# A change to a kernel

A Trainium2 kernel in Tile for eight cores. Each change is traced through the code before it is run; then its result is given, and at the end why.

## The inputs

From the reference program:

~~~python
D_MODEL = 1024
BATCH = 1
SEQ = 256
DEPTH = 2
N_EVEN = (DEPTH + 1) // 2
N_ODD = DEPTH // 2
EPS = 1e-6
GRID_W = 64
MEM_LEN = 256
MEM_HEADS = 4
MEM_HEAD_DIM = 64
MEM_WIDTH = MEM_HEADS * MEM_HEAD_DIM
NA_HEADS = 12
NA_HEAD_DIM = 64
NA_WIDTH = NA_HEADS * NA_HEAD_DIM
NA_WIN_ROWS = 8
NA_WIN_COLS = 16
NA_QBLOCK = 16
NA_BAND = 32
GLA_HEADS = 4
GLA_DK = 96
GLA_DV = 192
GLA_KW = GLA_HEADS * GLA_DK
GLA_VW = GLA_HEADS * GLA_DV
GLA_GATE_RANK = 16
GLA_GATE_NORM = 16.0
GLA_CHUNK = 64
D_FF = 2816
N_EXPERTS = 8
TOP_K = 2
D_FF_EXPERT = 3584
MOE_BLOCK = 256
MIX_WIDTH = NA_WIDTH + MEM_WIDTH
EVEN_IN = 3 * NA_WIDTH + MEM_WIDTH
ODD_IN = 2 * GLA_KW + 2 * GLA_VW + 2 * GLA_GATE_RANK + MEM_WIDTH
kernel_name = "hybrid_natten_gla_moe_encoder"
_drawn_inputs = setup_float32
def setup_float32(seed: int = 0) -> dict:
    key = jax.random.key(0)
    ks = iter(jax.random.split(key, 32))
    D = D_MODEL
    def nrm(shape, scale):
        return scale * jax.random.normal(next(ks), shape, jnp.float32)
    def gain(shape):
        return 1.0 + nrm(shape, 0.02)
    return {
        "x": nrm((BATCH, SEQ, D), 1.0),
        "mem": nrm((BATCH, MEM_LEN, D), 1.0),
        "even_norm1": gain((N_EVEN, D)),
        "even_w_in": nrm((N_EVEN, D, EVEN_IN), D ** -0.5),
        "even_rpb": nrm((N_EVEN, NA_HEADS, 2 * NA_WIN_ROWS - 1, 2 * NA_WIN_COLS - 1), 0.2),
        "even_w_out": nrm((N_EVEN, MIX_WIDTH, D), MIX_WIDTH ** -0.5),
        "even_norm2": gain((N_EVEN, D)),
        "even_w_gate": nrm((N_EVEN, D, D_FF), D ** -0.5),
        "even_w_up": nrm((N_EVEN, D, D_FF), D ** -0.5),
        "even_w_down": nrm((N_EVEN, D_FF, D), D_FF ** -0.5),
        "odd_norm1": gain((N_ODD, D)),
        "odd_w_in": nrm((N_ODD, D, ODD_IN), D ** -0.5),
        "odd_w_gk_fwd": nrm((N_ODD, GLA_GATE_RANK, GLA_KW), GLA_GATE_RANK ** -0.5),
        "odd_b_gk_fwd": nrm((N_ODD, GLA_KW), 0.1),
        "odd_w_gk_bwd": nrm((N_ODD, GLA_GATE_RANK, GLA_KW), GLA_GATE_RANK ** -0.5),
        "odd_b_gk_bwd": nrm((N_ODD, GLA_KW), 0.1),
        "odd_g_norm": gain((N_ODD, GLA_DV)),
        "odd_w_out": nrm((N_ODD, MIX_WIDTH, D), MIX_WIDTH ** -0.5),
        "odd_norm2": gain((N_ODD, D)),
        "odd_w_router": nrm((N_ODD, D, N_EXPERTS), D ** -0.5),
        "odd_w_gate": nrm((N_ODD, N_EXPERTS, D, D_FF_EXPERT), D ** -0.5),
        "odd_w_up": nrm((N_ODD, N_EXPERTS, D, D_FF_EXPERT), D ** -0.5),
        "odd_w_down": nrm((N_ODD, N_EXPERTS, D_FF_EXPERT, D), D_FF_EXPERT ** -0.5),
        "mem_norm": gain((D,)),
        "w_mem_kv": nrm((D, 2 * MEM_WIDTH), D ** -0.5),
        "final_norm": gain((D,)),
    }
def setup_float32(seed=0):
    import zlib
    import numpy as np
    out = dict(_drawn_inputs(seed))
    spreads = {}
    factors = {'even_norm1': 2.964,
     'odd_b_gk_fwd': 17.678,
     'mem_norm': 8.0,
     'final_norm': 21.973,
     'even_norm2': 5.982,
     'odd_w_gk_fwd': 7.024,
     'odd_w_gk_bwd': 8.0,
     'odd_b_gk_bwd': 8.0,
     'odd_g_norm': 59.508,
     'odd_norm2': 8.0,
     'odd_norm1': 2.762}
    for name, (base, spread) in spreads.items():
        noise = np.random.default_rng([zlib.crc32(name.encode()), seed]).standard_normal(out[name].shape)
        drawn = base * np.exp(spread * noise) if base else spread * noise
        out[name] = __import__('jax').numpy.asarray(drawn.astype(out[name].dtype))
    for name, factor in factors.items():
        out[name] = (out[name] * factor).astype(out[name].dtype)
    return out
def setup_inputs():
    return {k: jnp.asarray(v).astype(jnp.bfloat16) for k, v in setup_float32(0).items()}
~~~

## The kernel

This version passes the check below. Parts that the changes do not touch are left out, as marked.

~~~python
from concourse import mybir
import concourse.bass as bass
import numpy as np
A = mybir.AluOpType
F = mybir.ActivationFunctionType
AX = mybir.AxisListType
bf = mybir.dt.bfloat16
f32 = mybir.dt.float32
i32 = mybir.dt.int32
hp = mybir.dt.float16
ALL = ("core_a", "core_b", "hbm")
GROUPS = [list(range(8))]
EPS = 1e-6
NB = 88
OVER = 84
def input_shard_spec():
    return {
        "odd_w_gate": (None, ALL, None, None),
        "odd_w_up": (None, ALL, None, None),
        "odd_w_down": (None, ALL, None, None),
        "even_w_gate": (None, None, ALL),
        "even_w_up": (None, None, ALL),
        "even_w_down": (None, ALL, None),
        "even_w_out": (None, None, ALL),
        "odd_w_out": (None, None, ALL),
    }
def _const_table():
# ... lines 28 to 37 left out
    for k, v in parts.items():
        offs[k] = (o, o + v.shape[1])
        o += v.shape[1]
        cols.append(v)
    return np.concatenate(cols, 1).astype(np.float32), offs
def kernel(tc, ins, outs):
    nc = tc.nc
    V, S, T, G, SP = nc.vector, nc.scalar, nc.tensor, nc.gpsimd, nc.sync
# ... lines 46 to 48 left out
    ds = bass.ds
    ET = mybir.EngineType
# ... lines 51 to 53 left out
    with es:
        P = es.enter_context(tc.sbuf_pool(name="persist", bufs=1))
        pp = es.enter_context(tc.psum_pool(name="ps", bufs=1))
        def bank(dt=f32):
            n = 512 if dt == f32 else 1024
            return pp.tile([128, n], dt, name="b", tag="b", bufs=8)
        wg = P.tile([128, 8, 3584], bf, name="wg")
        wu = P.tile([128, 8, 3584], bf, name="wu")
        cst = P.tile([128, table.shape[1]], bf, name="cst")
        tri = P.tile([128, 960], bf, name="tri")
        C = {k: cst[:, a:b] for k, (a, b) in offs.items()}
        C |= dict(below=tri[:, 0:64], fwd=tri[:, 64:192], tf=tri[:, 192:576], tb=tri[:, 576:960])
        rows = P.tile([128, 1], f32, name="rows")
        ident = C["ident"]
        identh = P.tile([128, 128], hp, name="identh")
        idf = P.tile([128, 128], f32, name="idf")
        onesh = P.tile([128, 1], hp, name="onesh")
        ones16 = P.tile([128, 128], bf, name="ones16")
        ones = P.tile([128, 1], bf, name="ones")
        iota = P.tile([128, 256], bf, name="iota")
        epsc = P.tile([128, 1], f32, name="epsc")
# ... lines 75 to 80 left out
        def triangles():
            lo, hi = slice(0, 64), slice(64, 128)
            def put(dst, part, cols, op, val):
                G.tensor_scalar(dst, iota[part, cols], rows[part], val, op0=op, op1=A.mult)
            tf, tb, fwd, below, every = C["tf"], C["tb"], C["fwd"], C["below"], slice(0, 128)
            put(tf[:, 0:128], every, every, A.is_lt, 1 / 16)
            put(tf[:, 256:384], every, every, A.is_ge, 1 / 16)
            put(tb[:, 0:128], every, every, A.is_le, 1 / 16)
            put(tb[:, 256:384], every, every, A.is_gt, 1 / 16)
            for m, v in ((tf[:, 128:256], 0.0), (tb[:, 128:256], 0.0), (fwd, 1.0)):
                G.memset(m, v)
            put(tf[hi, 192:256], hi, hi, A.is_ge, 1 / 16)
            put(tf[lo, 128:192], lo, lo, A.is_lt, -1 / 16)
            put(tb[lo, 128:192], lo, lo, A.is_le, 1 / 16)
            put(tb[hi, 192:256], hi, hi, A.is_gt, -1 / 16)
            for h in (lo, hi):
                put(fwd[h, h], h, h, A.is_ge, 1.0)
                put(below[h], h, h, A.is_lt, 1.0)
        EXP_LN, EXP_TANH = "natural_log_exp_and_others", "exp_and_others"
        def small(n, name, dt=f32):
            return P.tile([128, n], dt, name=name)
        def rsqrt(ss, n, mul, name, keep=False):
            x = small(n, name + "x")
            y = small(n, name + "y")
            V.tensor_scalar(x[:], ss, mul, EPS, op0=A.mult, op1=A.add)
            G.tensor_tensor(y[:], x[:], mhalf[:, 0:n], op=A.pow)
            return x if keep else None, y
        mhalf = small(2, "mhalf")
        G.memset(mhalf[:], -0.5)
        def rsqrt_act(ss, mul, name):
            x, y = small(2, name + "x"), small(2, name + "y")
            S.activation(x[:], ss, F.Ln, bias=epsc[:], scale=mul)
            S.activation(y[:], x[:], F.Exp, scale=-0.5)
            return y
        def exchange(dst, src, pattern, kind="repeat", pre=(), then=()):
            with tc.collective(replica_groups=GROUPS, shared_outs=[dst], sems=1) as cc:
                (recv,) = cc.sems
                shake = next(i for i in reversed(nc.cur_bb.bb.instructions) if "RemoteDMA" in type(i).__name__)
                with tc.issue_after(shake):
                    for d, _ in pre:
                        G.memset(gate_of(d), 0.0)
                inc = cc.remote_dma_broadcast_einops(dst, src, remote_sem=recv, **{kind: pattern})
                for d, _ in then:
                    tc.keep_in_program_order(G.memset(gate_of(d), 0.0))
                cc.wait_inc(recv, inc, acquire=[dst])
            load(pre)
            load(then)
        wgs = ins["odd_w_gate"][0, 0].rearrange("(k p) n -> p k n", p=128)
        wus = ins["odd_w_up"][0, 0].rearrange("(k p) n -> p k n", p=128)
        quarters = []
        for c in range(7):
            for t_, s_ in ((wg, wgs), (wu, wus)):
                for o in (c * 512, c * 512 + 256):
                    quarters += [(t_, s_, o, 0), (t_, s_, o, 4)]
        def gate_of(d):
            return d[0:1, 0, 0:1] if len(d.shape) == 3 else d[0:1, 0:1]
        def take(n):
            items = []
            while n > 0:
                t_, s_, o, k = quarters.pop(0)
                e = 4
                n -= 1
                if k == 0 and n > 0:
                    quarters.pop(0)
                    n -= 1
                    e = 8
                items.append((t_[:, k:k + e, o:o + 256], s_[:, k:k + e, o:o + 256]))
            return items
        def load(items):
            for d, s_ in items:
                SP.dma_start(out=d, in_=s_)
        Ectx = contextlib.ExitStack()
        E = Ectx.enter_context(tc.sbuf_pool(name="early", bufs=1))
        E1ctx = contextlib.ExitStack()
        E1 = E1ctx.enter_context(tc.sbuf_pool(name="stage1", bufs=1))
        ordered.enter_context(tc.manual_schedule(engines={ET.PE, ET.DVE, ET.Activation, ET.SP}))
        x = ins["x"]
        mem = ins["mem"]
        x_sb = E1.tile([128, 2, 1024], bf, name="x_sb")
        SP.dma_start(out=x_sb[:, 0, :], in_=x[0, 0:128, :])
        zz = E1.tile([128, 512], bf, name="zz")
        V.memset(zz[:], 0.0)
        SP.dma_start(out=x_sb[:, 1, :], in_=x[0, 128:256, :])
        SP.dma_start(out=cst[:], in_=ctab[:, :])
        mem_sb = E1.tile([128, 2, 1024], bf, name="mem_sb")
        pid = SP.partition_id()
        jj = SP.snap(pid // 2)
        hf = SP.snap(pid % 2)
        pidv = V.partition_id()
        hfv = V.snap(pidv % 2)
        pidp = T.partition_id()
        hfp = T.snap(pidp % 2)
        graw = E1.tile([40, 128], bf, name="graw")
        S.dma_start(out=graw[0:8, :], in_=ins["even_norm1"][0].rearrange("(k p) -> k p", p=128))
        S.preload_act_table_set(EXP_LN)
        S.dma_start(out=graw[32:40, :], in_=ins["mem_norm"].rearrange("(k p) -> k p", p=128))
        for i, n in enumerate(["even_norm2", "odd_norm1", "odd_norm2"]):
            S.dma_start(out=graw[8 + i * 8:16 + i * 8, :], in_=ins[n][0].rearrange("(k p) -> k p", p=128))
        wkv = E1.tile([128, 8, 128], bf, name="wkv")
        wmv = ins["w_mem_kv"].rearrange("(k p) n -> p k n", p=128)
        w1 = wu[:, :, 2752:3584]
        win = ins["even_w_in"][0].rearrange("(k p) n -> p k n", p=128)
        SP.dma_start(out=w1[:, :, 0:256], in_=win[:, :, ds(jj * 192, 256)])
        SP.dma_start(out=w1[:, :, 256:512], in_=win[:, :, ds(jj * 192 + 768, 256)])
        for t in range(2):
            SP.dma_start(out=mem_sb[:, t, :], in_=mem[0, t * 128:(t + 1) * 128, :])
        SP.dma_start(out=w1[:, :, 768:832], in_=win[:, :, ds(jj * 64 + 2304, 64)])
        rawb = E1.tile([128, 3, 157], bf, name="rawb")
        bias = E1.tile([128, 3, 4, 64], bf, name="bias")
        rpb = ins["even_rpb"]
        pidg = G.partition_id()
        jjg, hfg = G.snap(pidg // 2), G.snap(pidg % 2)
        for qr in range(2):
            off = (jjg * 45 + 7 - hfg * 2 - qr) * 31 - 48
            G.dma_start(out=rawb[qr * 64:(qr + 1) * 64], in_=bass.AP(rpb, off, [[1, 64], [465, 3], [1, 157]]))
        SP.dma_start(out=wkv[:, :, 0:64], in_=wmv[:, :, ds(jj * 64, 64)])
        SP.dma_start(out=wkv[:, :, 64:128], in_=wmv[:, :, ds(jj * 64 + 256, 64)])
        SP.dma_start(out=w1[:, :, 512:768], in_=win[:, :, ds(jj * 192 + 1536, 256)])
        wo1 = E.tile([128, 4, 2, 128], bf, name="wo1")
        w_o = ins["even_w_out"][0]
        SP.dma_start(out=wo1[:, :, 0, :], in_=w_o[0:768, :].rearrange("(j r) n -> r j n", j=4)[0:128])
        SP.dma_start(out=wo1[0:64, :, 1, :], in_=w_o[0:768, :].rearrange("(j r) n -> r j n", j=4)[128:192])
        SP.dma_start(out=wo1[64:128, :, 1, :], in_=w_o[768:1024, :].rearrange("(j r) n -> r j n", j=4))
        wgu = E.tile([128, 8, 704], bf, name="wgu")
        SP.dma_start(out=wgu[:, :, 0:352], in_=ins["even_w_gate"][0].rearrange("(k p) n -> p k n", p=128))
        SP.dma_start(out=wgu[:, :, 352:704], in_=ins["even_w_up"][0].rearrange("(k p) n -> p k n", p=128))
        wd = E.tile([128, 3, 1024], bf, name="wd")
        wdv = ins["even_w_down"][0]
        down_loads = []
        for i in range(3):
            n = 96 if i == 2 else 128
            down_loads.append((wd[0:n, i, :], wdv[i * 128:i * 128 + n, :]))
        load(take(4))
        wi = E.tile([128, 8, 640], bf, name="wi")
        woin = ins["odd_w_in"][0].rearrange("(k p) n -> p k n", p=128)
        odd0_loads = [(wi[:, :, 96:128], woin[:, :, 2304:2336]), (wi[:, :, 0:96], woin[:, :, ds(jj * 96 + 384, 96)])]
        def load_odd1():
            SP.dma_start(out=wi[:, :, 128:224], in_=woin[:, :, ds(jj * 96, 96)])
            SP.dma_start(out=wi[:, :, 224:288], in_=woin[:, :, ds(jj * 64 + 2336, 64)])
            SP.dma_start(out=wi[:, :, 288:384], in_=woin[:, :, ds(pid * 96 + 1536, 96)])
            SP.dma_start(out=wi[:, :, 384:640], in_=woin[:, :, ds(jj * 192 + 768, 256)])
        wgk = E.tile([128, 192], bf, name="wgk")
        G.memset(wgk[96:128, :], 0.0)
        triangles()
        bgk = E.tile([128, 192], bf, name="bgk")
        gnb = E.tile([128, 96], bf, name="gnb")
        wo2 = E.tile([128, 8, 128], bf, name="wo2")
        w_o2 = ins["odd_w_out"][0]
        wr = P.tile([128, 8], bf, name="wr")
        g4own = P.tile([128, 1], bf, name="g4own")
        gfin = P.tile([128, 128], bf, name="gfin")
        def load_odd2():
            SP.dma_start(out=wgk[96:112, 0:96], in_=ins["odd_w_gk_fwd"][0][:, ds(jj * 96, 96)])
            SP.dma_start(out=wgk[112:128, 96:192], in_=ins["odd_w_gk_bwd"][0][:, ds(jj * 96, 96)])
            SP.dma_start(out=bgk[:, 0:96], in_=ins["odd_b_gk_fwd"][0, ds(jj * 96, 96)].partition_broadcast(128))
            SP.dma_start(out=bgk[:, 96:192], in_=ins["odd_b_gk_bwd"][0, ds(jj * 96, 96)].partition_broadcast(128))
            SP.dma_start(out=gnb[:], in_=ins["odd_g_norm"][0, ds(hf * 96, 96)].partition_broadcast(128))
            SP.dma_start(out=wo2[0:96], in_=w_o2[0:768, :].rearrange("(r p) n -> p r n", p=96))
            SP.dma_start(out=wo2[96:128], in_=w_o2[768:1024, :].rearrange("(r p) n -> p r n", p=32))
            SP.dma_start(out=wr[:], in_=ins["odd_w_router"][0][ds(pid * 128, 128), :])
            SP.dma_start(out=g4own[:], in_=ins["odd_norm2"][0, ds(pid * 128, 128)].unsqueeze(1))
            SP.dma_start(out=gfin[:], in_=ins["final_norm"][ds(pid * 128, 128)].partition_broadcast(128))
        def warm(n, src=tri, b=None):
            b = b or bank()
            for _ in range(n):
                T.matmul(b[:], src[:, 0:128], src[:, 0:512], start=True, stop=True)
        warm(8, zz)
        pg = bank(bf)
        gT = P.tile([128, 40], f32, name="gT")
        T.transpose(pg[:, 0:40], graw[:], ident[0:40, 0:40])
        sx, smm = small(2, "sx"), small(2, "smm")
        ux = E1.tile([128, 2, 1024], hp, name="ux")
        um = E1.tile([128, 2, 1024], hp, name="um")
        S.activation(ux[:, 0, :], x_sb[:, 0, :], F.Square, accum_out=sx[:, 0:1])
        V.tensor_copy(identh[:], ident)
        V.scalar_tensor_tensor(ux[:, 1, :], x_sb[:, 1, :], 1.0, x_sb[:, 1, :], op0=A.mult, op1=A.mult, accum_out=sx[:, 1:2])
        rx = rsqrt_act(sx[:], 1.0 / 1024, "rx")
        for t in range(2):
            V.tensor_scalar(ux[:, t, :], x_sb[:, t, :], rx[:, t:t + 1], None, op0=A.mult)
        V.tensor_copy(gT[:], pg[:, 0:40])
        def transposed(u, gcol, name):
            uT = E1.tile([128, 8, 256], hp, name=name)
            for g in range(4):
                b = bank(hp)
                for t in range(2):
                    for k in range(2):
                        o = k * 256 + t * 128
                        T.transpose(b[:, o:o + 128], u[:, t, (2 * g + k) * 128:(2 * g + k + 1) * 128], identh[:])
                if g % 2 == 0:
                    V.tensor_tensor(uT[:, 2 * g:2 * g + 2, :], b[:, 0:512].rearrange("p (k f) -> p k f", k=2),
                                    gT[:, gcol + 2 * g:gcol + 2 * g + 2].unsqueeze(2).to_broadcast([128, 2, 256]), op=A.mult)
                else:
                    for k in range(2):
                        S.activation(uT[:, 2 * g + k, :], b[:, k * 256:(k + 1) * 256], F.Copy, scale=gT[:, gcol + 2 * g + k:gcol + 2 * g + k + 1])
            return uT
        uT = transposed(ux, 0, "uT")
        warm(5, zz)
        S.activation(um[:, 0, :], mem_sb[:, 0, :], F.Square, accum_out=smm[:, 0:1])
        qT = E1.tile([128, 3, 128], hp, name="qT")
        kT = E1.tile([128, 2, 256], hp, name="kT")
        v1 = E1.tile([128, 2, 192], hp, name="v1")
        kmT = P.tile([64, 256], hp, name="kmT")
        vm = P.tile([128, 2, 64], hp, name="vm")
        vmo = P.tile([128, 2, 32], hp, name="vmo")
        for a_ in range(4):
            V.tensor_tensor(bias[:, :, a_, :], rawb[:, :, 31 * a_:31 * a_ + 64], C["mask"].unsqueeze(1).to_broadcast([128, 3, 64]), op=A.add)
        V.scalar_tensor_tensor(um[:, 1, :], mem_sb[:, 1, :], 1.0, mem_sb[:, 1, :], op0=A.mult, op1=A.mult, accum_out=smm[:, 1:2])
        pq, pk, pk2 = bank(), bank(), bank()
        for k in range(8):
# ... lines 290 to 295 left out
        for t in range(2):
            V.tensor_scalar(um[:, t, :], mem_sb[:, t, :], rm[:, t:t + 1], None, op0=A.mult)
        for k in range(8):
            T.matmul(pk2[0:64, 0:256], w1[:, k, 384:448], uT[:, k, :], start=k == 0, stop=k == 7)
# ... lines 300 to 306 left out
        def score(u):
            lo, ti = LO[u], TI[u]
            o = sc[(0, 1, 0, 2)[u]][:, (0, 0, 256, 0)[u]:(256, 256, 512, 256)[u]]
            if u < 3:
                T.matmul(o, C["anti"], bias[:, u].rearrange("p a k -> p (a k)"), start=True, stop=False)
                T.matmul(o, qT[lo:lo + 64, ti, :], kT[lo:lo + 64, ti, :], start=False, stop=True)
            else:
                T.matmul(o, qT[0:64, 2, :], kmT[:], start=True, stop=True)
        LO, TI = (0, 64, 0, 64), (0, 0, 1, 1)
        nmx, sm, rc = small(4, "nmx"), small(4, "sm"), small(4, "rc")
        Pm = E1.tile([128, 4, 256], hp, name="Pm")
        PT = E1.tile([128, 4, 2, 128], hp, name="PT")
        def soft(u):
            s_ = sc[(0, 1, 0, 2)[u]][:, (0, 0, 256, 0)[u]:(256, 256, 512, 256)[u]]
            V.tensor_reduce(nmx[:, u:u + 1], s_, axis=AX.X, op=A.max, negate=True)
            S.activation(Pm[:, u, :], s_, F.Exp, bias=nmx[:, u:u + 1], scale=1.0, accum_out=sm[:, u:u + 1])
        def norm_p(u):
            V.reciprocal(rc[:, u:u + 1], sm[:, u:u + 1])
            V.tensor_scalar(Pm[:, u, :], Pm[:, u, :], rc[:, u:u + 1], None, op0=A.mult)
        score(0)
        score(1)
        score(2)
        memT = transposed(um, 32, "memT")
        pkm = bank()
        for k in range(8):
            T.matmul(pkm[0:64, 0:256], wkv[:, k, 0:64], memT[:, k, :], start=k == 0, stop=k == 7)
        soft(0)
        V.tensor_copy(kmT[:], pkm[0:64, 0:256])
        pv = bank()
        def values1(t):
            for k in range(8):
                T.matmul(pv[:, t * 192:(t + 1) * 192], uT[:, k, t * 128:(t + 1) * 128], w1[:, k, 512:704], start=k == 0, stop=k == 7)
        values1(0)
        soft(1)
        score(3)
        soft(2)
        soft(3)
        values1(1)
        pvm = bank()
        for t in range(2):
            for k in range(8):
                T.matmul(pvm[:, t * 64:(t + 1) * 64], memT[:, k, t * 128:(t + 1) * 128], wkv[:, k, 64:128], start=k == 0, stop=k == 7)
        S.activation(v1[:].rearrange("p a b -> p (a b)"), pv[:, 0:384], F.Copy)
        S.copy(vm[:].rearrange("p a b -> p (a b)"), pvm[:, 0:128])
        G.tensor_copy(vmo[:], vm[:, :, ds(hfg * 32, 32)])
        ptr = [bank(hp), bank(hp)]
        for u in range(4):
            norm_p(u)
            for kt in range(2):
                o = (u % 2) * 256 + kt * 128
                T.transpose(ptr[u // 2][:, o:o + 128], Pm[:, u, kt * 128:(kt + 1) * 128], identh[:])
            if u % 2:
                (S.copy, V.tensor_copy)[u // 2](PT[:, u - 1:u + 1].rearrange("p u a b -> p (u a b)"), ptr[u // 2][:, 0:512])
        po = bank()
        for u in range(4):
            lo, ti = LO[u], TI[u]
            for kt in range(2):
                lhs = v1[:, kt, u * 64:(u + 1) * 64] if u < 3 else vm[:, kt, :]
                T.matmul(po[lo:lo + 64, ti * 128:(ti + 1) * 128], lhs, PT[:, u, kt, :], start=kt == 0, stop=kt == 1)
        mix1 = E1.tile([128, 256], hp, name="mix1")
        V.tensor_copy(mix1[:], po[:, 0:256])
        ev1 = E.tile([128, 8, 256], hp, name="ev1", tag="ev", bufs=2)
        exchange(ev1[:], mix1[:], "R p f -> S p R f", then=odd0_loads)
        G.tensor_copy(idf[:], ident)
        wguh, wih = (w[:].bitcast(hp) for w in (wgu, wi))
        for k in range(8):
            V.tensor_scalar(wguh[:, k, :], wgu[:, k, :], gT[:, 8 + k:9 + k], None, op0=A.mult)
        warm(6)
        ph = bank()
        for t in range(2):
            T.matmul(ph[:, t * 128:(t + 1) * 128], x_sb[:, t, ds(pidp * 128, 128)], ident, start=t == 0, stop=False)
        for j in range(4):
            for ft in range(2):
                T.matmul(ph[:, 0:256].rearrange("p (t f) -> p t f", t=2), wo1[:, j, ft, :],
                         ev1[:, 2 * j:2 * j + 2, ft * 128:(ft + 1) * 128], start=False, stop=(j == 3 and ft == 1))
        h1 = P.tile([128, 256], f32, name="h1", tag="hA")
        h1b = E.tile([128, 256], hp, name="h1b")
        S.copy(h1b[:], ph[:, 0:256])
        V.tensor_copy(h1[:], ph[:, 0:256])
        ev2 = E.tile([128, 8, 256], hp, name="ev2", tag="ev", bufs=2)
        exchange(ev2[:], h1b[:], "R p f -> S p R f", pre=take(1), then=down_loads)
        load_odd1()
        load_odd2()
        load(take(3))
        warm(8)
        E1ctx.close()
        E2ctx = contextlib.ExitStack()
        E2 = E2ctx.enter_context(tc.sbuf_pool(name="stage2", bufs=1, reuse_waits="tile"))
        S.preload_act_table_set(EXP_TANH)
        def stat_T(ev, name):
            sq = E2.tile([128, 8, 256], hp, name="sqT", tag="big", bufs=2)
            V.tensor_tensor(sq[:, 0:5, :], ev[:, 0:5, :], ev[:, 0:5, :], op=A.mult)
            S.activation(sq[:, 5:8, :], ev[:, 5:8, :], F.Square)
            b = bank()
            for t in range(2):
                for k in range(8):
                    T.matmul(b[:, t:t + 1], sq[:, k, t * 128:(t + 1) * 128], onesh[:], start=k == 0, stop=k == 7)
            return b
        pgt = [bank(), bank()]
        put = [bank(), bank()]
        for k in range(8):
            T.matmul(pgt[0][:, 0:352], ev2[:, k, 0:128], wguh[:, k, 0:352], start=k == 0, stop=k == 7)
        bst2 = stat_T(ev2, "r2")
        _, r2 = rsqrt(bst2[:, 0:2], 2, 1.0 / 1024, "r2")
        for k in range(8):
            T.matmul(put[0][:, 0:352], ev2[:, k, 0:128], wguh[:, k, 352:704], start=k == 0, stop=k == 7)
        for k in range(8):
            T.matmul(pgt[1][:, 0:352], ev2[:, k, 128:256], wguh[:, k, 0:352], start=k == 0, stop=k == 7)
        r2h, r2c = small(2, "r2h"), small(2, "r2c")
        V.tensor_scalar(r2h[:], r2[:], 0.5, None, op0=A.mult)
        V.tensor_tensor(r2c[:], r2h[:], r2[:], op=A.mult)
        hT = E2.tile([128, 3, 256], hp, name="hT")
        ths = [E2.tile([128, 352], f32, name="th", tag="th", bufs=2) for _ in range(2)]
        hids = [E2.tile([128, 352], hp, name="hid", tag="hid", bufs=2) for _ in range(2)]
        def tanh_of(t):
            S.activation(ths[t][:], pgt[t][:, 0:352], F.Tanh, scale=r2h[:, t:t + 1])
        def hid_of(t):
            th = ths[t]
            V.scalar_tensor_tensor(th[:], th[:], 1.0, pgt[t][:, 0:352], op0=A.add, op1=A.mult)
            V.scalar_tensor_tensor(hids[t][:], put[t][:, 0:352], r2c[:, t:t + 1], th[:], op0=A.mult, op1=A.mult)
        tanh_of(0)
        part1 = E2.tile([128, 8, 256], hp, name="part1", tag="big", bufs=2)
        def hidden_T(t):
            b = bank(hp)
            for i in range(3):
                n = 96 if i == 2 else 128
                T.transpose(b[0:n, i * 128:(i + 1) * 128], hids[t][:, i * 128:i * 128 + n], identh[:])
            cp = (S.copy, V.tensor_copy)[t]
            cp(hT[:, 0:2, t * 128:(t + 1) * 128], b[:, 0:256].rearrange("p (a f) -> p a f", a=2))
            cp(hT[0:96, 2, t * 128:(t + 1) * 128], b[0:96, 256:384])
        def put1(ks):
            for k in ks:
                T.matmul(put[1][:, 0:352], ev2[:, k, 128:256], wguh[:, k, 352:704], start=k == 0, stop=k == 7)
        def down1(t):
            for h in range(2):
                b = bank()
                for f in range(4):
                    for i in range(3):
                        kk = 96 if i == 2 else 128
                        T.matmul(b[:, f * 128:(f + 1) * 128], wd[0:kk, i, (4 * h + f) * 128:(4 * h + f + 1) * 128], hT[0:kk, i, t * 128:(t + 1) * 128], start=i == 0, stop=i == 2)
                (S.copy, V.tensor_copy)[h](part1[:, 4 * h:4 * h + 4, t * 128:(t + 1) * 128], b[:].rearrange("p (a f) -> p a f", a=4))
# ... lines 448 to 456 left out
        for k in range(8):
            V.tensor_scalar(wih[:, k, :], wi[:, k, :], gT[:, 16 + k:17 + k], None, op0=A.mult)
        S.preload_act_table_set(EXP_LN)
        rcv1 = E2.tile([128, 8, 256], hp, name="rcv1", tag="big", bufs=2)
        exchange(rcv1[:], part1[:], "R p S f -> S p R f", kind="rearrange", then=take(2))
        warm(7)
        h2 = P.tile([128, 256], f32, name="h2")
        h2b = E2.tile([128, 256], hp, name="h2b")
# ... lines 465 to 469 left out
        ev4 = E.tile([128, 8, 256], hp, name="ev4", tag="ev", bufs=2)
        exchange(ev4[:], h2b[:], "R p f -> S p R f", pre=take(1), then=take(19))
        warm(14)
        pkz = bank()
        for k in range(8):
            T.matmul(pkz[:, 0:256], wih[:, k, 0:128], ev4[:, k, :], start=k == 0, stop=k == 7)
        zT = E2.tile([128, 256], hp, name="zT")
        kT2 = E2.tile([96, 256], hp, name="kT2")
        qT2 = E2.tile([96, 256], hp, name="qT2")
# ... lines 479 to 481 left out
        def memory_q(ks):
            for k in ks:
                T.matmul(pqm[0:64, 0:256], wih[:, k, 224:288], ev4[:, k, :], start=k == 0, stop=k == 7)
        memory_q(range(4))
        for t in range(2):
            T.matmul(pz2[:, t * 192:(t + 1) * 192], zT[96:128, t * 128:(t + 1) * 128], wgk[96:128, :], start=True, stop=True)
        memory_q(range(4, 8))
        r3 = rsqrt_act(bst[:, 0:2], 1.0 / 1024, "r3")
# ... lines 490 to 495 left out
        def values(t):
            for k in range(8):
                T.matmul(pv2[:, t * 192:(t + 1) * 192], ev4[:, k, t * 128:(t + 1) * 128], wih[:, k, 384:576], start=k == 0, stop=k == 7)
        z = E2.tile([128, 2, 192], f32, name="z")
        az = E2.tile([128, 2, 192], f32, name="az")
        for t in range(2):
            V.scalar_tensor_tensor(z[:, t, :], pz2[:, t * 192:(t + 1) * 192], r3[:, t:t + 1], bgk[:], op0=A.mult, op1=A.add)
            S.activation(az[:, t, :], z[:, t, :], F.Abs)
        S.activation(az[:], az[:], F.Exp, scale=-1.0)
# ... lines 505 to 508 left out
        qmT = E2.tile([64, 256], hp, name="qmT")
        V.tensor_copy(qmT[:], pqm[0:64, 0:256])
        nm2, sm2, rc2 = small(2, "nm2"), small(2, "sm2"), small(2, "rc2")
        P2 = E2.tile([128, 2, 256], hp, name="P2")
        PT2 = E2.tile([128, 2, 256], hp, name="PT2")
        V.tensor_scalar(qT2[:], pq3[0:96, 0:256], 96.0 ** -0.5, None, op0=A.mult)
        lg = E2.tile([128, 2, 192], hp, name="lg")
        for t in range(2):
            V.scalar_tensor_tensor(lg[:, t, :], z[:, t, :], 0.0, az[:, t, :], op0=A.min, op1=A.subtract)
        tg = E2.tile([128, 2, 96], f32, name="tg")
        sg = E2.tile([128, 2, 96], f32, name="sg")
        gg = E2.tile([128, 2, 96], f32, name="gg")
# ... lines 521 to 537 left out
        for d in range(2):
            a = E2.tile([96, 512], bf, name="ep%d" % d)
            b = E2.tile([96, 256], bf, name="em%d" % d)
# ... lines 541 to 546 left out
        v2 = E2.tile([128, 2, 192], hp, name="v2")
# ... lines 548 to 550 left out
        for d in range(2):
# ... lines 552 to 559 left out
            for c in range(4):
                r0, st, k0 = (c % 2) * 64, c // 2, c * 64
                o = pX[r0:r0 + 64, st * 256 + k0:st * 256 + k0 + 64] if d == 0 else pY[r0:r0 + 64, st * 64:st * 64 + 64]
                T.matmul(o, b[:, k0:k0 + 64], a[:, 128 + k0:192 + k0], start=True, stop=True)
            for c in range(2):
# ... lines 565 to 567 left out
            if d == 0:
                T.matmul(pX[:, 128:256], a[:, 0:128], a[:, 384:512], start=True, stop=True)
            else:
                T.matmul(pX[:, 256:384], a[:, 384:512], a[:, 0:128], start=True, stop=True)
        for t in range(2):
            V.tensor_scalar(sg[:, t, :], pB[:, t * 96:(t + 1) * 96], r3[:, t:t + 1], -80.0, op0=A.mult, op1=A.max)
        AT = E2.tile([128, 768], bf, name="AT")
        YT = E2.tile([128, 2, 64], bf, name="YT")
# ... lines 576 to 579 left out
        for a_ in range(2):
            V.tensor_tensor(AT[:, a_ * 384:a_ * 384 + 128], pX[:, a_ * 384:a_ * 384 + 128], C["fwd"], op=A.mult)
        V.tensor_tensor(YT[:], pY[:, 0:128].rearrange("p (a b) -> p a b", a=2), C["below"].unsqueeze(1).to_broadcast([128, 2, 64]), op=A.mult)
        pt = bank(hp)
        for t in range(2):
            for kt in range(2):
                T.transpose(pt[:, t * 256 + kt * 128:t * 256 + (kt + 1) * 128], P2[:, t, kt * 128:(kt + 1) * 128], identh[:])
        po2 = [bank(), bank()]
        warm(2, b=po2[0])
        for t in range(2):
            for s in range(2):
                T.matmul(po2[t][:, 0:192], AT[:, s * 256 + t * 128:s * 256 + (t + 1) * 128], v2[:, s, :], start=s == 0, stop=False)
            for h in range(2):
                r = slice(h * 64, h * 64 + 64)
                T.matmul(po2[t][r, 0:192], YT[r, t, :], v2[r, t, :], start=False, stop=True)
        V.tensor_copy(PT2[:].rearrange("p a b -> p (a b)"), pt[:, 0:512])
        V.reciprocal(rc2[:], sm2[:])
        V.tensor_tensor(gg[:], tg[:], sg[:], op=A.mult)
        V.tensor_tensor(gg[:], gg[:], gnb[:].unsqueeze(1).to_broadcast([128, 2, 96]), op=A.mult)
        pom = bank()
        for t in range(2):
            for kt in range(2):
                T.matmul(pom[:, t * 32:(t + 1) * 32], PT2[:, t, kt * 128:(kt + 1) * 128], vmo[:, kt, :], start=kt == 0, stop=kt == 1)
        so, xo2, ro = small(2, "so"), small(2, "xo2"), small(2, "ro")
        junk = E2.tile([128, 192], bf, name="junk", tag="junk", bufs=2)
        for t in range(2):
            S.activation(junk[:], po2[t][:, 0:192], F.Square, accum_out=so[:, t:t + 1])
        V.scalar_tensor_tensor(xo2[:], so[:], 1.0 / 192, ex3[:], op0=A.mult, op1=A.add)
        S.activation(xo2[:], xo2[:], F.Ln)
        S.activation(ro[:], xo2[:], F.Exp, scale=-0.5)
        mix2 = E2.tile([128, 2, 128], bf, name="mix2")
        for t in range(2):
            V.tensor_scalar(mix2[:, t, 96:128], pom[:, t * 32:(t + 1) * 32], rc2[:, t:t + 1], None, op0=A.mult)
        pm = bank(bf)
        pT3 = bank()
        warm(3, b=pT3)
        for t in range(2):
            V.scalar_tensor_tensor(mix2[:, t, 0:96], po2[t][:, ds(hfv * 96, 96)], ro[:, t:t + 1], gg[:, t, :], op0=A.mult, op1=A.mult)
            T.transpose(pm[:, t * 128:(t + 1) * 128], mix2[:, t, :], ident)
        mixT = E2.tile([128, 256], bf, name="mixT")
        V.tensor_copy(mixT[:], pm[:, 0:256])
        ev5 = E.tile([128, 8, 256], bf, name="ev5", tag="ev", bufs=2)
        exchange(ev5[:], mixT[:], "R p f -> S p R f", pre=take(1), then=take(3))
        wrs = P.tile([128, 8], f32, name="wrs")
        V.tensor_scalar(wrs[:], wr[:], g4own[:], None, op0=A.mult)
        warm(8, b=pT3)
        for c in range(8):
            T.matmul(pT3[:, 0:256], wo2[:, c, :], ev5[:, c, :], start=c == 0, stop=c == 7)
        h3T = P.tile([128, 256], f32, name="h3T", tag="hA")
        V.tensor_tensor(h3T[:], pT3[:, 0:256], h2[:], op=A.add)
        ph3 = bank()
        for t in range(2):
            T.transpose(ph3[:, t * 128:(t + 1) * 128], h3T[:, t * 128:(t + 1) * 128], idf[:])
        h3 = P.tile([128, 2, 128], f32, name="h3")
        PAY = 128 + 18
        pay = P.tile([128, PAY], f32, name="pay")
        sq3 = P.tile([128, 256], bf, name="sq3")
        S.activation(sq3[:], h3T[:], F.Square)
        S.copy(pay[:, 0:128].bitcast(hp), ph3[:, 0:256])
        plg = bank()
        for t in range(2):
            T.matmul(plg[:, t * 8:(t + 1) * 8], h3T[:, t * 128:(t + 1) * 128], wrs[:, 0:8], start=True, stop=True)
        for t in range(2):
            T.matmul(plg[:, 16 + t:17 + t], sq3[:, t * 128:(t + 1) * 128], ones[:, 0:1], start=True, stop=True)
        V.tensor_copy(pay[:, 128:PAY], plg[:, 0:18])
        V.tensor_copy(h3[:].rearrange("p a b -> p (a b)"), ph3[:, 0:256])
        junk3 = P.tile([128, 128], bf, name="junk3")
        E2ctx.close()
        Ectx.close()
        Lp = es.enter_context(tc.sbuf_pool(name="late", bufs=1, reuse_waits="tile"))
        ev6 = Lp.tile([128, 8, PAY], f32, name="ev6", tag="ev6")
        exchange(ev6[:], pay[:], "R p f -> S p R f", pre=take(1), then=take(len(quarters)))
        warm(15)
        wdn = Lp.tile([128, 28, 1024], bf, name="wdn")
        wds = ins["odd_w_down"][0, 0].rearrange("(m p) n -> p m n", p=128)
        for c in range(7):
            for o, n in ((0, 2), (2, 2)) if c < 6 else ((0, 2), (2, 1), (3, 1)):
                SP.dma_start(out=wdn[:, c * 4 + o:c * 4 + o + n, :], in_=wds[:, c * 4 + o:c * 4 + o + n, :])
        fs = small(18, "fs")
# ... lines 659 to 663 left out
        for t in range(2):
            V.max(m8[:, t * 8:(t + 1) * 8], fs[:, t * 8:(t + 1) * 8])
        V.tensor_copy(le[:].unsqueeze(2), fs[:, 0:16].rearrange("p (t e) -> p t e", t=2)[:, :, ds(pidv, 1)])
        selb = small(2, "selb", bf)
        V.tensor_tensor(selb[:], le[:], mv[:, :, 1], op=A.is_ge)
        SU = C["tb"][:, 256:384]
# ... lines 670 to 684 left out
        Gm = Lp.tile([128, 2, 256], hp, name="Gm")
        def gather_onehot(o, n):
            for t in range(2):
                V.tensor_scalar(Gm[:, t, o:o + n], iota[:, o:o + n], pos[:, t:t + 1], selr[:, t:t + 1], op0=A.is_equal, op1=A.mult)
# ... lines 689 to 692 left out
        Gw = Lp.tile([128, 2, 256], bf, name="Gw")
# ... lines 694 to 708 left out
        over = Lp.tile([128, 2, 1024], bf, name="over")
        G.memset(over[:], 0.0)
        XT = Lp.tile([128, 8, 88], bf, name="XT", tag="XT")
        hidE = Lp.tile([128, 28, 88], bf, name="hidE", tag="hidE")
        yT = Lp.tile([128, 8, 88], bf, name="yT")
        y = Lp.tile([88, 1024], bf, name="y")
        GwT = Lp.tile([88, 256], bf, name="GwT")
        def gather(Gm, o, n, XT):
            for h in range(2):
                b = bank()
                bv = b[:, 0:4 * n].rearrange("p (s c) -> p s c", s=4)
                for s in range(4):
                    for t in range(2):
                        T.matmul(bv[:, s, :], hv[:, t, h * 4 + s, :], Gm[:, t, o:o + n], start=t == 0, stop=t == 1)
                V.tensor_tensor(XT[:, h * 4:(h + 1) * 4, 0:n], bv, gT[:, 24 + h * 4:28 + h * 4].unsqueeze(2).to_broadcast([128, 4, n]), op=A.mult)
        def gate_up(n, c, XT, hidE):
            bg, bu = bank(), bank()
            gv = bg[:, 0:4 * n].rearrange("p (s c) -> p s c", s=4)
            uv = bu[:, 0:4 * n].rearrange("p (s c) -> p s c", s=4)
            for ks in ((range(4), range(4, 8)) if c == 0 else (range(8),)):
                for w, v_ in ((wg, gv), (wu, uv)):
                    for m in range(4):
# ... lines 731 to 733 left out
            th = Lp.tile([128, 4, 88], f32, name="the", tag="the", bufs=2)
# ... lines 735 to 737 left out
        def scatter_T(Gw, o, n, GwT):
            pgw = bank(bf)
            for t in range(2):
                T.transpose(pgw[0:n, t * 128:(t + 1) * 128], Gw[:, t, o:o + n], ident)
            S.copy(GwT[0:n, :], pgw[0:n, 0:256])
        def down(n, c, bd, hidE):
            for q in range(2):
                for f in range(8):
                    bv = bd[f // 4][:, (f % 4) * n:(f % 4 + 1) * n]
                    for m in (2 * q, 2 * q + 1):
                        T.matmul(bv, wdn[:, c * 4 + m, f * 128:(f + 1) * 128], hidE[:, c * 4 + m, 0:n],
                                 start=c == 0 and m == 0 and f % 4 == 0, stop=c == 5 and m == 3 and f % 4 == 3)
        def tokens_first(n, bd, yb, yT, last=False):
            for h in range(2):
                (V.tensor_copy, S.copy)[h](yT[:, h * 4:(h + 1) * 4, 0:n], bd[h][:, 0:4 * n].rearrange("p (s c) -> p s c", s=4))
            for h in range(2):
                for s in range(4):
                    T.matmul(yb[h][0:n, s * 128:(s + 1) * 128], yT[:, h * 4 + s, 0:n], ident, start=last and s == 0, stop=last and s == 3)
        def down_rows(n, yb, ms, hidE):
            for m in ms:
                for h in range(2):
                    T.matmul(yb[h][0:n, :], hidE[:, m, 0:n], wdn[:, m, h * 512:(h + 1) * 512], start=m == 24, stop=m == 27)
        def over_passes(n):
            X2 = Lp.tile([128, 8, 88], bf, name="X2", tag="XT")
            h2_ = Lp.tile([128, 28, 88], bf, name="hidO", tag="ob")
            Gs, Gws = yT[:, 0:2, :].bitcast(hp), yT[:, 2:4, :]
            tho = Lp.tile([128, 4, 88], f32, name="tho", tag="the", bufs=2)
            th, zero = tho[:, 0, 0:n], tho[:, 2, :].bitcast(bf)[:, 0:128]
            with tc.For_i(0, cv - NB, n) as o:
# ... lines 767 to 770 left out
                with tc.For_i(0, 28) as m:
# ... lines 772 to 776 left out
                    V.scalar_tensor_tensor(th, th, 1.0, gu[:, 0:n], op0=A.add, op1=A.mult)
                    V.scalar_tensor_tensor(h2_[:, ds(m, 1), 0:n], gu[:, n:2 * n].unsqueeze(1), 0.5, th.unsqueeze(1), op0=A.mult, op1=A.mult)
                scatter_T(Gws, 0, n, GwT)
                bd = [bank(), bank()]
# ... lines 781 to 806 left out
        part = Lp.tile([128, 2, 8, 128], bf, name="part", tag="ob")
# ... lines 808 to 821 left out
        for h in range(2):
            for t in range(2):
                T.matmul(comb[h][t][:], GwT[0:NB, t * 128:(t + 1) * 128], y[0:NB, h * 512:(h + 1) * 512], start=t == 1, stop=True)
                dst = part[:, t, h * 4:(h + 1) * 4, :].rearrange("p a b -> p (a b)")
                if t == 0:
                    S.copy(dst, comb[h][t][:])
                else:
                    V.tensor_tensor(dst, comb[h][t][:], over[:, t, h * 512:(h + 1) * 512], op=A.add)
        rcv = Lp.tile([128, 8, 2, 128], bf, name="rcv", tag="hidE")
        exchange(rcv[:], part[:], "R p t S f -> S p R t f", kind="rearrange")
        h4 = [bank(), bank()]
        for t in range(2):
# ... lines 834 to 841 left out
        for t in range(2):
            V.tensor_tensor(pb[:, t], h4[t][:, 0:128], gfin[:], op=A.mult)
            S.activation(junk3[:], h4[t][:, 0:128], F.Square, accum_out=pf2[:, t:t + 1])
        ev8 = Lp.tile([128, 8, 130], f32, name="ev8", tag="ev6")
        exchange(ev8[:], pay2, "R p f -> S p R f")
        fs2 = small(2, "fs2")
        V.tensor_reduce(fs2[:], ev8[:, :, 128:130].rearrange("p r f -> p f r"), axis=AX.X, op=A.add)
        rF = rsqrt_act(fs2[:], 1.0 / 1024, "rF")
        ob = Lp.tile([128, 2, 8, 128], bf, name="ob", tag="ob")
# ... lines 851 to 857 left out
~~~

## The check

Each version is built for the chip and then run in the instruction-level simulator with its race detector on. The run must end, and the outputs must be finite and agree with the reference within bounds. A version can fail by a data race, a semaphore race, a deadlock, NaN or inf, wrong values, a read of memory that it has not written, or a refusal by the build. The simulator fills memory that was never written with NaN and refuses most reads of bytes that still belong to an earlier tile. Tile gives a tile its slot at its first write; tiles of one tag take their slots in the order in which the code first writes them, while other ready work may be reordered; a deadlock over slots is found when the kernel is built.

## Change 1, to the kernel above

~~~diff
--- before.py
+++ after.py
@@ -163,6 +163,8 @@
         SP.dma_start(out=x_sb[:, 1, :], in_=x[0, 128:256, :])
         SP.dma_start(out=cst[:], in_=ctab[:, :])
         mem_sb = E1.tile([128, 2, 1024], bf, name="mem_sb")
+        for t in range(2):
+            SP.dma_start(out=mem_sb[:, t, :], in_=mem[0, t * 128:(t + 1) * 128, :])
         pid = SP.partition_id()
         jj = SP.snap(pid // 2)
         hf = SP.snap(pid % 2)
@@ -182,8 +184,6 @@
         win = ins["even_w_in"][0].rearrange("(k p) n -> p k n", p=128)
         SP.dma_start(out=w1[:, :, 0:256], in_=win[:, :, ds(jj * 192, 256)])
         SP.dma_start(out=w1[:, :, 256:512], in_=win[:, :, ds(jj * 192 + 768, 256)])
-        for t in range(2):
-            SP.dma_start(out=mem_sb[:, t, :], in_=mem[0, t * 128:(t + 1) * 128, :])
         SP.dma_start(out=w1[:, :, 768:832], in_=win[:, :, ds(jj * 64 + 2304, 64)])
         rawb = E1.tile([128, 3, 157], bf, name="rawb")
         bias = E1.tile([128, 3, 4, 64], bf, name="bias")
@@ -198,9 +198,8 @@
         SP.dma_start(out=w1[:, :, 512:768], in_=win[:, :, ds(jj * 192 + 1536, 256)])
         wo1 = E.tile([128, 4, 2, 128], bf, name="wo1")
         w_o = ins["even_w_out"][0]
-        SP.dma_start(out=wo1[:, :, 0, :], in_=w_o[0:768, :].rearrange("(j r) n -> r j n", j=4)[0:128])
-        SP.dma_start(out=wo1[0:64, :, 1, :], in_=w_o[0:768, :].rearrange("(j r) n -> r j n", j=4)[128:192])
-        SP.dma_start(out=wo1[64:128, :, 1, :], in_=w_o[768:1024, :].rearrange("(j r) n -> r j n", j=4))
+        for r, p in ((0, 96), (768, 32)):
+            SP.dma_start(out=wo1[r // 8:r // 8 + p], in_=w_o[r:r + 8 * p, :].rearrange("(j p f) n -> p j f n", j=4, f=2))
         wgu = E.tile([128, 8, 704], bf, name="wgu")
         SP.dma_start(out=wgu[:, :, 0:352], in_=ins["even_w_gate"][0].rearrange("(k p) n -> p k n", p=128))
         SP.dma_start(out=wgu[:, :, 352:704], in_=ins["even_w_up"][0].rearrange("(k p) n -> p k n", p=128))
@@ -214,11 +213,6 @@
         wi = E.tile([128, 8, 640], bf, name="wi")
         woin = ins["odd_w_in"][0].rearrange("(k p) n -> p k n", p=128)
         odd0_loads = [(wi[:, :, 96:128], woin[:, :, 2304:2336]), (wi[:, :, 0:96], woin[:, :, ds(jj * 96 + 384, 96)])]
-        def load_odd1():
-            SP.dma_start(out=wi[:, :, 128:224], in_=woin[:, :, ds(jj * 96, 96)])
-            SP.dma_start(out=wi[:, :, 224:288], in_=woin[:, :, ds(jj * 64 + 2336, 64)])
-            SP.dma_start(out=wi[:, :, 288:384], in_=woin[:, :, ds(pid * 96 + 1536, 96)])
-            SP.dma_start(out=wi[:, :, 384:640], in_=woin[:, :, ds(jj * 192 + 768, 256)])
         wgk = E.tile([128, 192], bf, name="wgk")
         G.memset(wgk[96:128, :], 0.0)
         triangles()
@@ -229,17 +223,29 @@
         wr = P.tile([128, 8], bf, name="wr")
         g4own = P.tile([128, 1], bf, name="g4own")
         gfin = P.tile([128, 128], bf, name="gfin")
-        def load_odd2():
-            SP.dma_start(out=wgk[96:112, 0:96], in_=ins["odd_w_gk_fwd"][0][:, ds(jj * 96, 96)])
-            SP.dma_start(out=wgk[112:128, 96:192], in_=ins["odd_w_gk_bwd"][0][:, ds(jj * 96, 96)])
-            SP.dma_start(out=bgk[:, 0:96], in_=ins["odd_b_gk_fwd"][0, ds(jj * 96, 96)].partition_broadcast(128))
-            SP.dma_start(out=bgk[:, 96:192], in_=ins["odd_b_gk_bwd"][0, ds(jj * 96, 96)].partition_broadcast(128))
-            SP.dma_start(out=gnb[:], in_=ins["odd_g_norm"][0, ds(hf * 96, 96)].partition_broadcast(128))
-            SP.dma_start(out=wo2[0:96], in_=w_o2[0:768, :].rearrange("(r p) n -> p r n", p=96))
-            SP.dma_start(out=wo2[96:128], in_=w_o2[768:1024, :].rearrange("(r p) n -> p r n", p=32))
-            SP.dma_start(out=wr[:], in_=ins["odd_w_router"][0][ds(pid * 128, 128), :])
-            SP.dma_start(out=g4own[:], in_=ins["odd_norm2"][0, ds(pid * 128, 128)].unsqueeze(1))
-            SP.dma_start(out=gfin[:], in_=ins["final_norm"][ds(pid * 128, 128)].partition_broadcast(128))
+        def load_odd():
+            def bc(src, n, i):
+                return ins[src][0, ds(i * n, n)].partition_broadcast(128)
+            rest = take(4)
+            load([
+                (wi[:, :, 128:224], woin[:, :, ds(jj * 96, 96)]),
+                (wgk[96:112, 0:96], ins["odd_w_gk_fwd"][0][:, ds(jj * 96, 96)]),
+                (wi[:, :, 224:288], woin[:, :, ds(jj * 64 + 2336, 64)]),
+                (wgk[112:128, 96:192], ins["odd_w_gk_bwd"][0][:, ds(jj * 96, 96)]),
+                (wi[:, :, 288:384], woin[:, :, ds(pid * 96 + 1536, 96)]),
+                (bgk[:, 0:96], bc("odd_b_gk_fwd", 96, jj)),
+                (wi[:, :, 384:640], woin[:, :, ds(jj * 192 + 768, 256)]),
+                (bgk[:, 96:192], bc("odd_b_gk_bwd", 96, jj)),
+                (wo2[0:96], w_o2[0:768, :].rearrange("(r p) n -> p r n", p=96)),
+                (gnb[:], bc("odd_g_norm", 96, hf)),
+                (wo2[96:128], w_o2[768:1024, :].rearrange("(r p) n -> p r n", p=32)),
+                (wr[:], ins["odd_w_router"][0][ds(pid * 128, 128), :]),
+                rest[0],
+                (g4own[:], ins["odd_norm2"][0, ds(pid * 128, 128)].unsqueeze(1)),
+                rest[1],
+                (gfin[:], ins["final_norm"][ds(pid * 128, 128)].partition_broadcast(128)),
+                *rest[2:],
+            ])
         def warm(n, src=tri, b=None):
             b = b or bank()
             for _ in range(n):
@@ -359,10 +365,11 @@
                 (S.copy, V.tensor_copy)[u // 2](PT[:, u - 1:u + 1].rearrange("p u a b -> p (u a b)"), ptr[u // 2][:, 0:512])
         po = bank()
         for u in range(4):
-            lo, ti = LO[u], TI[u]
-            for kt in range(2):
-                lhs = v1[:, kt, u * 64:(u + 1) * 64] if u < 3 else vm[:, kt, :]
-                T.matmul(po[lo:lo + 64, ti * 128:(ti + 1) * 128], lhs, PT[:, u, kt, :], start=kt == 0, stop=kt == 1)
+            for f in range(2):
+                for kt in range(2):
+                    lhs = v1[:, kt, u * 64:(u + 1) * 64] if u < 3 else vm[:, kt, :]
+                    T.matmul(po[u * 32:(u + 1) * 32, f * 128:(f + 1) * 128], lhs.rearrange("p (d f) -> p f d", f=2)[:, f, :], PT[:, u, kt, :],
+                             start=kt == 0, stop=kt == 1)
         mix1 = E1.tile([128, 256], hp, name="mix1")
         V.tensor_copy(mix1[:], po[:, 0:256])
         ev1 = E.tile([128, 8, 256], hp, name="ev1", tag="ev", bufs=2)
@@ -385,9 +392,7 @@
         V.tensor_copy(h1[:], ph[:, 0:256])
         ev2 = E.tile([128, 8, 256], hp, name="ev2", tag="ev", bufs=2)
         exchange(ev2[:], h1b[:], "R p f -> S p R f", pre=take(1), then=down_loads)
-        load_odd1()
-        load_odd2()
-        load(take(3))
+        load_odd()
         warm(8)
         E1ctx.close()
         E2ctx = contextlib.ExitStack()
@@ -619,7 +624,7 @@
         mixT = E2.tile([128, 256], bf, name="mixT")
         V.tensor_copy(mixT[:], pm[:, 0:256])
         ev5 = E.tile([128, 8, 256], bf, name="ev5", tag="ev", bufs=2)
-        exchange(ev5[:], mixT[:], "R p f -> S p R f", pre=take(1), then=take(3))
+        exchange(ev5[:], mixT[:], "R p f -> S p R f", pre=take(1), then=take(4))
         wrs = P.tile([128, 8], f32, name="wrs")
         V.tensor_scalar(wrs[:], wr[:], g4own[:], None, op0=A.mult)
         warm(8, b=pT3)
~~~

### Trace

1. The hunks in order.
 - (a) The two `mem_sb` loads move up the SP queue, ahead of `pid`, the `w1` loads and the `graw` section.
 - (b) `wo1` [128, 4, 2, 128] is filled by two DMAs instead of three, with a different row order of `w_o`.
 - (c) `load_odd1` and `load_odd2` become one `load_odd`, with interleaved order, a helper `bc`, and `take(4)` in place of `take(3)`.
 - (d) The `po` matmuls go from 64-partition outputs to 32-partition outputs with a strided stationary operand. One PSUM tile of tag `b` is involved.
 - (e) The call site becomes `load_odd()`, after the `ev2` exchange.
 - (f) The `ev5` exchange takes `then=take(4)` rather than 3. This shifts the `quarters` list, which feeds `wg` and `wu`.

2. Hunk (a). Are the names bound, and does any reader come earlier? `mem = ins["mem"]` and `mem_sb = E1.tile(...)` both stand above the new loop. The loads use only the static `t`, so they need neither `pid` nor `jj`. The first reader is `S.activation(um[:, 0, :], mem_sb[:, 0, :], F.Square, ...)`, far below. `mem_sb` has its own name in a pool with `bufs=1`, so no other tile competes for its slot. No data wait left with the old position, because those two lines waited for no data.

3. Hunk (b), rows. `input_shard_spec` shards `even_w_out` on its last axis, so `w_o` is [1024, 128].
 - First trip, r=0, p=96: destination `wo1[0:96]`, source `w_o[0:768]` as `"(j p f) n -> p j f n"` with j=4, f=2. 768/8 = 96, so shape [96, 4, 2, 128]. Partition q, slot (j, f) receives row 192j + 2q + f.
 - Second trip, r=768, p=32: destination `wo1[96:128]`, source `w_o[768:1024]`. 256/8 = 32, so shape [32, 4, 2, 128]. Partition 96+d receives row 768 + 64j + 2d + f.

 All 128 partitions and all of (j, f) are written, so no byte is left unwritten. Partition is dim 0 of the destination and f, n are contiguous in both source and destination. The later destination dims step inside the partition's row, as a DMA requires.

4. Hunk (d), which feature lands where? `lhs` is [128, 64]; `rearrange("p (d f) -> p f d", f=2)[:, f, :]` is [128, 32] with step 2 from offset f, so column d is feature 2d+f of unit u. The output is `po[u*32:(u+1)*32, f*128:(f+1)*128]`.
 - u=0, f=0: partitions 0–31, columns 0–127, feature 2d.
 - u=1, f=1: partition 32+d, columns 128–255, feature 2d+1 of head 1. In `wo1`, q = 32+d and f=1 give row 192j + 64 + 2d + 1, which is head 1, feature 2d+1.
 - u=2: q = 64+d gives row 192j + 128 + 2d + f.
 - u=3: `vm`, partition 96+d against row 768 + 64j + 2d + f.

 The old layout sent head u, feature e to rows 192j + 64u + e and 768 + 64j + e; the new one pairs the same rows with the same features. The contraction merely sums in another order.

5. Does the consumer still read matching halves? `wo1[:, j, ft, :]` meets `ev1[:, 2 * j:2 * j + 2, ft * 128:(ft + 1) * 128]`. The columns ft*128.. of `mix1` are now f = ft for 128 queries, from both cores 2j and 2j+1. That index agrees with slot f of `wo1`. `V.tensor_copy(mix1[:], po[:, 0:256])` copies the same shape, and the exchange pattern is unchanged.

6. Are the 32-wide outputs legal, and do accumulation groups damage one another? The Trainium skill (TensorE page) allows output start partitions 0/32/64/96 as column tiles. The four here are exactly those, with K=128 rows and moving operand 128×128. The stationary operand is fp16 with a 4-byte step and starts at an even byte, which meets element alignment.

 For bits, the PSUM page says `start` clears the whole bank over the quadrants written. For u=1, f=0: kt=0 clears quadrant 1 and writes columns 0–127; kt=1 adds. Then f=1, kt=0 clears quadrant 1 again and writes columns 128–255; kt=1 adds. Group f=0 was already complete, and only bits are cleared, so its data stays. No two groups of one quadrant are open together, because kt is innermost. All four quadrants times 256 columns are written before the copy reads them.

 Could two matmuls collide in the bank? The same page restricts different row tiles; here every matmul uses all 128 rows, so only column tiles differ. The question has no ground left.

7. Hunk (c), names and coverage. `load`, `take`, `woin`, `wi`, `wgk`, `bgk`, `gnb`, `wo2`, `w_o2`, `wr`, `g4own`, `gfin` are all bound before the definition or call.
 - `bc("odd_b_gk_fwd", 96, jj)` is `ins[...][0, ds(jj*96, 96)].partition_broadcast(128)`, the old expression.
 - `bc("odd_g_norm", 96, hf)` is `ds(hf*96, 96)`, likewise.
 - `wi` columns: 0–128 from `odd0_loads`, then 128–224, 224–288, 288–384, 384–640, as before; the read `wi[:, k, :]` in the `wih` scaling finds all of them.
 - `wgk` rows 96–128 get the two blocks over the `G.memset(wgk[96:128, :], 0.0)`, a write-after-write that Tile orders.

 The ten former `load_odd2` transfers and four former `load_odd1` transfers all appear once.

8. The `quarters` count. There are 7·2·2·2 = 56 entries, alternating k=0, 4.
 - Early `load(take(4))`: two full items; 4 used.
 - `ev2` `pre=take(1)`: k=0, half item; 5 used.
 - `load_odd`, `take(4)`: k=4 half, a full pair, then k=0 half. Three items; 9 used. So `rest[0]`, `rest[1]` exist and `*rest[2:]` is one item.
 - `rcv1` `take(2)`: k=4 half, k=0 half; 11 used.
 - `ev4` `take(1)`: k=4; 12. `take(19)`: nine pairs plus a k=0 half; 31.
 - `ev5` `take(1)`: k=4; 32. `take(4)`: two pairs; 36.
 - `ev6` `take(1)`: k=0; 37. `take(len(quarters))` = 19: k=4 half and nine pairs; 56.

 Keyword arguments evaluate left to right, so `len(quarters)` is 19 after `pre`. In `take`, a pair is popped only from k=0, whose follower is its own k=4, so every slice is right and none is missed or repeated.

9. Does any load now overwrite `w1 = wu[:, :, 2752:3584]` early? Columns 2752 and up belong to c=5 and c=6, list entries 40 onward. At most 36 entries are used before `ev6`, and the last `w1` reads are stage-1 matmuls. The alias is one tile, so Tile sees the order anyway.

10. Gates. `gate_of(d)` writes `d[0:1, 0, 0:1]`, the first element of the slice itself. For a k=4 item that is row 4 of `t_`, inside the slice about to be loaded, and outside the k=0 half already loaded. So a memset never damages loaded data, and its own DMA follows it by a write-after-write. `rcv1` now has two gate memsets instead of one; `ev6` has ten in `then` instead of eleven. Each is followed by its own `load`.

11. Could the SP order in `load_odd` block? Its destinations are `E` and `P` tiles with their own slots, and fresh slices of `wg`/`wu`; the only data waits are on the early memset of `wgk`. Nothing in the list waits on an instruction that comes after it on SP. No removed line carried an explicit wait.

12. Weighing. The riskiest new access is the strided 32-column matmul into `po` at partitions 32u, together with the row order of `wo1`. It closes on `rearrange("(j p f) n -> p j f n", j=4, f=2)`, whose row 2q+f equals 64u + 2d + f at q = 32u + d. The parts left out do not touch these tiles' layout as far as the printed lines show. The forecast is a pass; the remaining doubt is a builder rule on the narrow outputs or on the changed DMA patterns.

Verdict before the run: it passes the check (chance of passing: 91 in 100).

### Result

The version passed the check.

## Why change 1 passed

A near version read memory that it had not written, or went out of bounds:

~~~text
concourse.bass_interp.WorkerFailure: Worker process crashed during simulation: 1 (exit code 1), 2 (exit code 1), 3 (exit code 1), 4 (exit code 1), 5 (exit code 1), 6 (exit code 1), 7 (exit code 1), 8 (exit code 1)
Worker 1 raised RuntimeError: Attempt to read data for sbuf tensor wg_100 (id: 6) accessed memory that's uninitialized
(The other workers' errors are in this exception's `raised`, and on stderr.)
~~~

From that version to this one:

~~~diff
--- before.py
+++ after.py
@@ -245,4 +245,5 @@
                 rest[1],
                 (gfin[:], ins["final_norm"][ds(pid * 128, 128)].partition_broadcast(128)),
+                *rest[2:],
             ])
         def warm(n, src=tri, b=None):
~~~

The place most easily broken is the count of `quarters`, because `take` removes an item from the list whether or not anyone loads it. The list has 56 entries, each a 4-block half. Before `load_odd`, `load(take(4))` and `pre=take(1)` use 5. `rest = take(4)` then returns three items: the k=4 half left over, a full pair, and a k=0 half.

`load_odd` issues `rest[0]`, `rest[1]` and, through `*rest[2:]`, the third. That last entry keeps the version right: every popped slice gets its DMA before the experts read `wg` and `wu`.

The near version lacks exactly `*rest[2:],`. By the order in which `quarters` is built, the entries are four for `wg`, four for `wu`, and so on. Entries 1 to 4 are `wg` at columns 0 and 256; 5 and 6 are `wu` at 0; 7 and 8 are `wu` at 256; entry 9 is `wg` at 512, blocks 0 to 3. That half was popped and never loaded, and the message names `wg_100` as read while uninitialized. The reading instruction is not named; it is likely the `gate_up` matmul for c=1.

The deciding rule comes from the code and the message: bytes taken off the list must be loaded before they are read.

On a chip. No chip run of this version is shown, and a pass in the simulator leaves that open.

The trace in hindsight. The forecast was right. Step 8 decided it: it counted three items from `take(4)` at 5 used, and noted that `rest[0]`, `rest[1]` and one item in `*rest[2:]` cover them; the totals 9, 11, 12, 31, 32, 36, 37, 56 recount correctly. Step 7 covered the other fourteen transfers.

Step 10 is also true in "`ev6` has ten in `then` instead of eleven". With the passing kernel's `take(3)` in both places, 34 entries were used before `ev6`, so 21 were left after its `pre` half: one k=4 half and ten pairs, eleven items; now 19 gives one half and nine pairs, ten items. That recounts true.

The pass settles the doubt about the builder's rules on narrow outputs and changed DMA patterns.

To carry over. When a change splits a list returned by a helper that pops from a shared queue, count the items it returns and confirm that each one is issued, including the tail after the indexed ones.
